# A change to a kernel

A Trainium2 kernel in raw Bass. Each change is traced through the code before it is run; then its result is given, and at the end why.

## The inputs

From the reference program:

~~~python
D_MODEL = 1024
BATCH = 1
SEQ = 256
DEPTH = 2
GRID_W = 64
N_MIXERS = 4
GROUP_WIDTH = D_MODEL // N_MIXERS
HEAD_DIM = 64
Q_BLOCK = 128
EPS = 1e-6
NA_HEADS = GROUP_WIDTH // HEAD_DIM
NA_WIN_ROWS = 8
NA_WIN_COLS = 16
DIFF_HEADS = GROUP_WIDTH // HEAD_DIM
DIFF_QK_DIM = HEAD_DIM // 2
DIFF_V_DIM = HEAD_DIM
GQA_HEADS = GROUP_WIDTH // HEAD_DIM
GQA_KV_HEADS = GQA_HEADS // 2
ROPE_THETA = 10000.0
MLA_HEADS = GROUP_WIDTH // HEAD_DIM
MLA_Q_LORA = GROUP_WIDTH
MLA_KV_LORA = GROUP_WIDTH // 2
MLA_NOPE_DIM = HEAD_DIM
MLA_ROPE_DIM = HEAD_DIM // 2
MLA_V_DIM = HEAD_DIM
D_FF = -(-8 * D_MODEL // (3 * 256)) * 256
IN_SIZES = (
    NA_HEADS * HEAD_DIM, NA_HEADS * HEAD_DIM, NA_HEADS * HEAD_DIM,
    DIFF_HEADS * 2 * DIFF_QK_DIM, DIFF_HEADS * 2 * DIFF_QK_DIM, DIFF_HEADS * DIFF_V_DIM,
    GQA_HEADS * HEAD_DIM, GQA_KV_HEADS * HEAD_DIM, GQA_KV_HEADS * HEAD_DIM,
    MLA_Q_LORA, MLA_KV_LORA, MLA_ROPE_DIM,
)
IN_WIDTH = sum(IN_SIZES)
A_HEADS = 8
TOP_K = 2
def setup_inputs(seed=0):
    out = dict(first_inputs(seed))
    for name, value in second_inputs(seed + 1).items():
        if name != "x":
            out[name + "_2"] = value
    return out
def setup_inputs(seed=0):
    import zlib
    import numpy as np
    out = dict(_drawn_inputs(seed))
    spreads = {}
    factors = {'gqa_q_norm': 4.39,
     'gqa_k_norm': 4.736,
     'mla_q_norm': 3.702,
     'ev_ckv_gain_2': 8.0,
     'ev_sinks_2': 64.0,
     'od_pe_k_2': 22.618,
     'od_pe_v_2': 4.062}
    for name, (base, spread) in spreads.items():
        noise = np.random.default_rng([zlib.crc32(name.encode()), seed]).standard_normal(out[name].shape)
        drawn = base * np.exp(spread * noise) if base else spread * noise
        out[name] = jnp.asarray(drawn.astype(out[name].dtype))
    for name, factor in factors.items():
        out[name] = (out[name] * factor).astype(out[name].dtype)
    return out
~~~

## The kernel

This version passes the check below. Parts that the changes do not touch are left out, as marked.

~~~python
import math
from contextlib import ExitStack, contextmanager
import numpy as np
import concourse.bass as bass
from concourse import mybir
F32 = mybir.dt.float32
U32 = mybir.dt.uint32
I32 = mybir.dt.int32
ALU = mybir.AluOpType
ACT = mybir.ActivationFunctionType
AX = mybir.AxisListType.X
P = 128
D = 1024
S = 256
# ... lines 15 to 36 left out
TILE = 32
FIRST = 3 * TILE
# ... lines 39 to 61 left out
    after = np.where(apart >= 0, f(0), f(NEG))
# ... lines 63 to 79 left out
class Lane:
# ... lines 81 to 98 left out
    def of(self, key, before=False):
        known = self.book["known"].get(key)
        if known is None:
            assert self.book["first"] or key[0] == "done", key
# ... lines 103 to 111 left out
    def own(self):
        sem, value = self.last or (self.landed, 16)
        if self.turn:
            return sem, self.turn[1] * self.book["step"].get((self.turn[0], sem.name), 0) + value
        return sem, value
    def back(self, what, n):
        if n < 0:
            return self.landed, 16
        if self.turn:
            first, last = self.book["span"].get((self.turn[0], what), (0, 0))
            if n < first:
                return self.of((*what, n + last + 1 - first), before=True)
# ... lines 124 to 140 left out
def plan(a):
# ... lines 142 to 145 left out
    def columns(w, width, k=KD, first=0):
        view = w.rearrange("(k p) c -> p k c", p=P)
        out = []
        for c0 in range(first, width, 512):
# ... lines 150 to 158 left out
    def stage(kind, **args):
        stages.append((kind, args))
# ... lines 161 to 166 left out
        groups, late = [], None
# ... lines 168 to 183 left out
    before = norm("pre", vec=a["pre_mix_norm"][0])
    for l in range(DEPTH):
        w_in = a["w_in"][l]
        stage("linear", lhs="hT", k=KD, blocks=columns(w_in, IN_W, first=1536), dst="proj", loose=True,
# ... lines 188 to 197 left out
        stage("linear", lhs="hT", k=KD, blocks=columns(w_in, 1024, first=512), dst="proj", loose=True)
# ... lines 199 to 204 left out
        stage("linear", lhs="hT", k=KD, blocks=columns(w_in, 1536, first=1024), dst="proj", loose=True)
        projected = len(stages) - 1
        preps, units, groups = [], [], []
# ... lines 208 to 213 left out
        groups.append(dict(slots=4, dv=HD, out=[(0, 4, "O", 0)]))
# ... lines 215 to 230 left out
        groups.append(dict(slots=4, dv=HD, out=[(0, 4, "O", 512)]))
# ... lines 232 to 240 left out
        groups.append(dict(slots=4, dv=HD, out=[(0, 4, "O", 768)]))
# ... lines 242 to 246 left out
        before = norm("rms2", vec=a["post_mix_norm"][l], vec2=a["pre_ffn_norm"][l])
# ... lines 248 to 273 left out
        groups = [dict(slots=2, dv=P, out=[(0, 2, "O", 256 * p)]) for p in range(2)]
# ... lines 275 to 290 left out
    preps, units, groups = [], [], []
# ... lines 292 to 303 left out
        groups.append(dict(slots=4, dv=HD, out=[(2 * m, 2, "O", 512 + 256 * m + P * g) for m in range(2)]))
# ... lines 305 to 309 left out
        groups.append(dict(slots=4, dv=HD, out=[(0, 4, "O", 256 * g)]))
# ... lines 311 to 314 left out
    before, _ = cross(0, layer_norm(0, 0, early=True))
    stage("ffn", groups=ffn(a["ff_w_gate_2"][0], a["ff_w_up_2"][0], a["ff_w_down_2"][0], D_FF), loose=True,
          turn=("X", before))
    before = layer_norm(0, 2)
# ... lines 319 to 324 left out
        stage("compress", n=n, w1=w1, w2=w2)
    stage("ended", preps=[dict(src="proj", pieces=[P * (2 * p + m) for m in range(2)], d=P, dst=("hT", 512 * p),
                               scale=HD ** -0.5) for p in range(4)])
    preps = [dict(src="proj", pieces=[1280, 1536], d=P, dst=("N", 1024), scale=1.0)]
    units, groups = [], []
    for p in range(8):
        tiles = [bias("causal", p + 8 * m) for m in range(2)]
        for branch in range(2):
            units.append(dict(needs=[0], group=p, dv=HD, causal=True, jobs=[
                dict(q=("hT", HD * m, HD, 256 * p), k=("N", HD * m, HD, 1024 + 256 * branch),
                     v=("proj", 1408 + 256 * branch + HD * m), slot=2 * m + branch, bias=tiles[m])
                for m in range(2)]))
        groups.append(dict(slots=4, dv=HD, gated=p))
    stage("attend", preps=preps, units=units, sets=groups, turn_at={11: (0, 4, 1), 15: (1, 5, 3)})
    attended = len(stages) - 1
    out(a["od_w_out_2"][0], [0, (2, 6, 5), 4, 1, 5, (3, 7, 7), 2, 6, 3, 7],
        waits={2: ("normed", attended, 5), 3: ("normed", attended, 7)})
    before, attended = cross(1, layer_norm(1, 0, early=True))
    stage("linear", lhs="hT", k=KD, blocks=columns(a["moe_w_router_2"][0], EXPERTS), dst="logits", loose=True,
          turn=("X", before), lead=1)
    stage("route", attended=attended, logits=len(stages) - 1, loose=True)
    per = D_EXP // 512
    flat = [{"w": 512} for _ in range(EXPERTS * per)]
    def gate_up(i):
        e, g = divmod(i, per)
        for key, name in (("gate", "moe_w_gate_2"), ("up", "moe_w_up_2")):
            flat[i][key] = block(a[name][0, e].rearrange("(k p) c -> p k c", p=P)[:, :, 512 * g:512 * g + 512], P, KD, 512)
    def lower(i):
        e, g = divmod(i, per)
        flat[i]["down"] = block(a["moe_w_down_2"][0, e, 512 * g:512 * g + 512, :].rearrange("(k p) c -> p k c", p=P),
                                P, 4, D)
    for q in range(0, len(flat) + 2, 2):
        for i in (q, q + 1):
            if i < len(flat):
                gate_up(i)
            if q:
                lower(i - 2)
    stage("first_slots", groups=flat)
# ... lines 363 to 369 stand in the diff
        if kind == "attend":
            units = args["units"]
            last = {j["bias"]: (n, m) for n, u in enumerate(units) for m, j in enumerate(u["jobs"])}
            for n, u in enumerate(units):
                u["first"] = n == 0 or units[n - 1]["group"] != u["group"]
                u["last"] = n == len(units) - 1 or units[n + 1]["group"] != u["group"]
                for m, j in enumerate(u["jobs"]):
                    j["bias_last"] = last[j["bias"]] == (n, m)
            args["prep_at"] = {}
            for m in range(len(args["preps"])):
                first = min(n for n, u in enumerate(units) if m in u["needs"])
                args["prep_at"].setdefault(max(first - 2, -1), []).append(m)
    return stages, blocks, biases, vectors
def build(nc, a, out, book, cut=None):
    stages, blocks, biases, vectors = plan(a)
    if cut is not None:
        stages = stages[:cut] + [("store_x", {})]
    expert_stages = [s for kind, s in stages if kind == "experts"]
    used_blocks = {b[0] for _, s in stages for b in s.get("blocks", [])}
    for _, s in stages:
        for g in s.get("groups", []):
            for x in (g if isinstance(g, list) else [g]):
                used_blocks |= {x["gate"], x["up"], x["down"]}
        used_blocks |= {s[k] for k in ("uk", "uv", "w1", "w2") if k in s}
    blocks = blocks[:max(used_blocks | {-1}) + 1]
    used_bias = {s["bias"] for _, s in stages if "bias" in s} | {j["bias"] for _, s in stages for u in s.get("units", []) for j in u["jobs"]}
    biases = biases[:max([b for b in used_bias if b is not None], default=-1) + 1]
    vectors = vectors[:max([s[k] for _, s in stages for k in ("vec", "vec2", "gain", "shift") if k in s], default=-1) + 1]
    with ExitStack() as ctx:
        def sb(name, shape, dt=F32):
            return ctx.enter_context(nc.sbuf_tensor(name, shape, dt))
        ps = {(r, n): ctx.enter_context(nc.psum_tensor(f"ps_{r}{n}", [P, 512], F32))
              for r, size in RINGS.items() for n in range(size)}
        book["sems"] = {}
        def sem(name):
            book["sems"][name] = ctx.enter_context(nc.semaphore(name))
            return book["sems"][name]
        a_full, a_free, d_full, d_free, s_full, s_free, x_full, x_free = (
            sem(n) for n in ("a_full", "a_free", "d_full", "d_free", "s_full", "s_free", "x_full", "x_free"))
# ... lines 409 to 419 left out
        dve_order, act_order, pool_order, exped, maxed = (
            sem(n) for n in ("dve_order", "act_order", "pool_order", "exped", "maxed"))
# ... lines 422 to 426 left out
        proj = sb("proj", [P, T, IN_W])
# ... lines 428 to 442 left out
        gate_t = sb("gate_t", [P, T, 48])
# ... lines 444 to 458 left out
        slot_row = window[:, 0:P]
        xs = [buf[:, 0:2 * KD * FIRST].rearrange("p (k s) -> p k s", k=KD) for buf in (
            hT[:, :, :].rearrange("p k s -> p (k s)"), N[:, :, :].rearrange("p t c -> p (t c)"))]
        pick2 = flat[:, 2048:2048 + 2 * T * FIRST].rearrange("p (t e s) -> p t e s", t=T, e=2)
        weigh2 = flat[:, 2560:2560 + 2 * T * FIRST].rearrange("p (t e s) -> p t e s", t=T, e=2)
# ... lines 464 to 466 left out
        gives = PR[0:FIRST, 0].rearrange("p a t s -> p (a t s)").rearrange("p (b e s) -> p b e s", b=2, e=2)
        hid_a = PT[:, 1, 0]
        hid_b = PT[:, 1, 1]
        place = small[:, 16:32].rearrange("p (t e) -> p t e", t=T)
# ... lines 471 to 533 left out
            return ps[r, n % RINGS[r]], n
        def emptied(lane, r, n):
            return lane.back(("free", r), n - RINGS[r])
        def leave(lane, n):
            lane.mark(("done", lane.name, n))
        def skewed(line, t):
            return bass.AP(line_d.tensor, line * P * 512 + 127 + P * (T - 1 - t), [[511, P], [1, S]])
        @block.sync
        def _(sp):
            lane = Lane(book, "sync", x_landed[0])
            for t in range(T):
                sp.dma_start(X[:, t, :], a["x"][0, t * P:(t + 1) * P, :]).then_inc(*lane.tick(x_landed[t], ("x", t), by=16))
                if t == 0:
                    sp.dma_start(vec[:, 0, :], vectors[0].unsqueeze(0).broadcast_to([P, D])).then_inc(
                        *lane.tick(first_vec_landed, ("vec", 0), by=16))
            def load(n, src):
                _, p, k, c = blocks[n]
                dst = slots[0:p, n % SLOTS, 0:k * c].rearrange("p (k c) -> p k c", k=k)
                with nc.allow_non_contiguous_dma(reason="narrow weights"):
                    sp.dma_start(dst, src).then_inc(*lane.tick(slot_landed[n % SLOTS], ("weights", n), by=16))
            for n in range(expert_stages[0]["first"] if expert_stages else len(blocks)):
                if n >= SLOTS:
                    sp.wait_ge(*lane.of(("used", n - SLOTS)))
                load(n, blocks[n][0])
            def expert(e, groups):
                gate, up, down = (w[0, bass.ds(e, 1)].rearrange("e (k p) c -> p (e k) c", p=P) for w in (
                    a["moe_w_gate_2"], a["moe_w_up_2"], a["moe_w_down_2"]))
                order = []
                for g, group in enumerate(groups):
                    c0 = 512 * g
                    order += [(group["gate"], gate[:, :, c0:c0 + 512]), (group["up"], up[:, :, c0:c0 + 512]),
                              (group["down"], down[:, 4 * g:4 * g + 4, :])]
                for n, src in sorted(order, key=lambda x: x[0]):
                    sp.wait_ge(*lane.back(("used",), n - SLOTS))
                    load(n, src)
            for s in expert_stages:
                for n in range(max(s["first"] - SLOTS, 0), s["first"]):
                    sp.wait_ge(*lane.of(("used", n)))
# ... lines 572 to 578 stand in the diff
                with sp.Else():
                    added = {sem.name: count for sem, count in lane.since(start)}
                    for n in range(s["first"] - SLOTS, s["first"]):
                        landed = slot_landed[n % SLOTS]
                        sp.wait_ge(*lane.of(("weights", n)))
                        sp.sem_inc(landed, added[landed.name])
            for t in range(T):
                for c in (0, 512):
                    sp.wait_ge(*lane.of(("last", t, c)))
                    sp.dma_start(out[0, t * P:(t + 1) * P, c:c + 512], X[:, t, c:c + 512]).then_inc(
                        *lane.tick(stored, ("stored",), by=16))
            sp.wait_ge(*lane.own())
        @block.gpsimd
        def _(pool):
            lane = Lane(book, "gpsimd", x_landed[0])
            with nc.allow_non_contiguous_dma(reason="small tables"):
                pool.dma_start(ident[:, :], a["c_ident"]).then_inc(*lane.tick(ident_landed, ("ident",), by=16))
                pool.wait_ge(*lane.of(("weights", 0)))
                for dst, src in ((onehot, a["c_bucket"]), (table, a["rel_table_2"]),
                                 (line_mask, a["c_line"].unsqueeze(0).broadcast_to([16, 2, 512])),
                                 (window[:, :], a["c_window"]),
                                 (rope_t[:, :, :, :, :].rearrange("p t a b c -> p t (a b c)"),
                                  a["c_rope"].rearrange("(t p) a b c -> p t (a b c)", p=P))):
                    pool.dma_start(dst, src).then_inc(*lane.tick(const_landed, ("const",), by=16))
                todo = []
                first_ffn = [kind for kind, _ in stages].index("ffn") if any(k == "ffn" for k, _ in stages) else -1
                for n, (kind, s) in enumerate(stages):
                    if n == first_ffn:
                        todo.append(("lines", n, None))
                    if kind == "small":
                        todo.append(("small", n, s["l"]))
                    if kind == "mem":
                        todo.append(("mem", n, None))
                    if kind == "latent_norm":
                        todo.append(("latent", n, None))
                    if kind == "compress":
                        todo.append(("pe", n, s["n"]))
                    for k in ("vec", "vec2", "gain", "shift"):
# ... lines 617 to 628 left out
                def tables():
                    for l in range(DEPTH):
# ... lines 631 to 633 left out
                        pool.wait_ge(*lane.own())
# ... lines 635 to 637 left out
                        pool.wait_ge(*lane.own())
                        pool.dma_start(table_d[l], padded.unsqueeze(1).broadcast_to([4 * NEAR, GRID_W, P])).then_inc(*lane.tick(table_stored, ("table_stored", l), by=16))
                    pool.wait_ge(*lane.of(("table_stored", DEPTH - 1)))
                for what, n, m in todo:
# ... lines 642 to 663 left out
                    elif what == "index":
                        pool.wait_ge(*lane.of(("done", "vector", stages[n][1]["attended"])))
                        pool.wait_ge(*lane.of(("done", "tensor", stages[n][1]["attended"])))
                        for dst, src in ((small[:, 0:8], spread(a["c_index"][0])), (slot_row, spread(a["c_slot"][0])),
# ... lines 668 to 682 left out
                    else:
# ... lines 684 to 688 left out
                        if kind == "na":
# ... lines 690 to 699 left out
                            pool.wait_ge(*lane.own())
# ... lines 701 to 711 left out
        def _(pe):
# ... lines 713 to 800 left out
            def attend(s, stage_n):
# ... lines 802 to 830 left out
                def values(u):
                    unit = units[u]
                    g, dv = unit["group"], unit["dv"]
                    if unit["first"]:
# ... lines 835 to 925 left out
            def down(group, n_group, pair, accs, first, final, tiles=range(T), ends=True):
                v = slot(group["down"])
                nf = group["w"] // P
                for f in range(nf):
                    if f % 2 == 0:
                        pe.wait_ge(*lane.of(("hidden", pair - (nf - 1) // 2 + f // 2)))
                    for t in tiles:
                        for half in range(2):
                            r, b, n = accs[t][half]
                            start, stop = first and f == 0, final and f == nf - 1
# ... lines 936 to 1050 left out
            def gather(g):
                pe.wait_ge(*lane.of(("picked", 2 * g)))
                for k0 in range(0, KD, 2):
                    b, n = bank(lane, "a")
                    pe.wait_ge(*emptied(lane, "a", n))
                    for k in range(k0, k0 + 2):
                        for t in range(T):
                            last = pe.matmul(b[:, (k - k0) * 2 * FIRST:(k - k0 + 1) * 2 * FIRST], X[:, t, k * P:(k + 1) * P],
                                             pick2[:, t].rearrange("p e s -> p (e s)"), start=(t == 0), stop=(t == T - 1))
                    last.then_inc(*lane.tick(a_full, ("full", "a", n), ("gathered", 2 * g), ("gathered", 2 * g + 1)))
            def turn_weights(g):
                pe.wait_ge(*lane.of(("weighed", g)))
                b, n = bank(lane, "a")
                pe.wait_ge(*emptied(lane, "a", n))
                for e in range(2):
                    for t in range(T):
                        last = pe.transpose(b[0:FIRST, (e * T + t) * P:(e * T + t + 1) * P], weigh2[:, t, e, :], ident[:, :])
                last.then_inc(*lane.tick(a_full, ("full", "a", n), ("weigh_turned", 2 * g), ("weigh_turned", 2 * g + 1)))
            def scatter(m):
                pe.wait_ge(*lane.of(("give", m)))
                pe.wait_ge(*lane.of(("y_e", m)))
                for t in range(T):
                    for half in range(2):
                        b, n = bank(lane, "s")
                        pe.wait_ge(*emptied(lane, "s", n))
                        pe.matmul(b[:, :], gives[:, m // 2 % 2, m % 2, t * P:(t + 1) * P],
                                  y_e[0:FIRST, 512 * half:512 * half + 512], start=True, stop=True).then_inc(
                            *lane.tick(s_full, ("full", "s", n), ("given", m)))
            def first_slots(groups):
                per = len(groups) // EXPERTS
                x_of = [xs[i // per // 2 % 2][:, :, i // per % 2 * FIRST:(i // per % 2 + 1) * FIRST] for i in range(len(groups))]
# ... lines 1082 to 1091 left out
                def down(i):
# ... lines 1093 to 1104 left out
                    for f in (0, 2):
                        first, final = at == 0 and f == 0, at == per - 1 and f == 2
                        for o in range(2):
                            for j, (c, half) in enumerate(((0, 0), (1, 0), (2, 0), (2, 1))):
                                last = pe.matmul(b0[TILE * j:TILE * j + TILE, :], mine(f + o, c),
                                                 v[:, f + o, 512 * half:512 * half + 512], start=(first and o == 0),
# ... lines 1111 to 1113 left out
                        for j, (c, o) in enumerate(((0, 0), (1, 0), (0, 1), (1, 1))):
                            last = pe.matmul(b1[TILE * j:TILE * j + TILE, :], mine(f + o, c), v[:, f + o, 512:1024],
                                             start=first, stop=final)
# ... lines 1117 to 1163 left out
            def expert(groups):
                m = state["pass"]
                state["pass"] += 1
                pe.wait_ge(*lane.of(("picked", m)))
# ... lines 1168 to 1226 left out
            for n, (kind, s) in enumerate(stages):
                ring_at[n] = dict(lane.ring)
                if kind == "lines":
                    pe.wait_ge(*lane.of(("const",)))
                    b, m = bank(lane, "d")
                    pe.wait_ge(*emptied(lane, "d", m))
                    pe.matmul(b[0:16, :], table, onehot, start=True, stop=True).then_inc(*lane.tick(d_full, ("full", "d", m)))
                elif kind in ("turn", "linear", "attend", "ffn", "index_scores", "latent_heads", "compress", "first_slots",
                              "experts", "ended") and not s.get("loose"):
                    pe.wait_ge(*lane.of(("done", "scalar", n - 1)))
                    pe.wait_ge(*lane.of(("done", "vector", n - 1)))
                    pe.wait_ge(*lane.of(("done", "gpsimd", n - 1)))
                for engine, before in s.get("after", []):
                    pe.wait_ge(*lane.of(("done", engine, before)))
                if kind == "turn":
                    turn(s)
                elif kind == "mem":
                    pe.wait_ge(*lane.of(("mem",)))
                    turn(dict(src="O", chunks=KD))
                elif kind == "linear":
                    if s["lhs"] == "memT":
                        pe.wait_ge(*lane.of(("memT",)))
                    linear(s, n)
                elif kind == "out":
                    out(s, n)
                elif kind == "attend":
                    attend(s, n)
                elif kind == "ffn":
                    ffn(s, n)
                elif kind == "index_scores":
                    index_scores(n)
                elif kind == "latent_heads":
                    latent_heads(s, n)
                elif kind == "compress":
                    compress(s, n)
                elif kind == "ended":
                    ended_branch(s, n)
                elif kind == "first_slots":
                    first_slots(s["groups"])
# ... lines 1266 to 1272 stand in the diff
                    with pe.Else():
                        pe.wait_ge(*before)
                        for sem, count in lane.since(start):
                            pe.sem_inc(sem, count)
                elif kind == "route":
                    route()
                leave(lane, n)
        @block.scalar
        def _(act):
            lane = Lane(book, "scalar", x_landed[0])
            state = {"pair": 0, "root": 0, "pass": 0, "e_group": 0}
            def root():
                r = state["root"]
                state["root"] += 1
                act.wait_ge(*lane.of(("variance", r)))
                w = book["width"].get(r, 1)
                act.activation(stat[:, 0:w], stat[:, 0:w], ACT.Sqrt).then_inc(*lane.tick(act_order, ("root", r)))
            def turn(s, *keys):
                dst = named[s["dst"]]
                for k0 in range(0, s["chunks"], 2):
                    b, n = bank(lane, "a")
                    act.wait_ge(*lane.of(("full", "a", n)))
                    w = min(2, s["chunks"] - k0)
                    act.activation(dst[:, k0:k0 + w, :].rearrange("p k s -> p (k s)"), b[:, 0:w * S], ACT.Copy).then_inc(*lane.tick(a_free, ("free", "a", n), *keys))
            def norm_roots(s):
                for _ in range(2 if s["mode"] == "rms2" else 1):
                    root()
            def turn_tile(s, stage_n, t):
                for k0 in (0, 4):
                    b, n = bank(lane, "s")
                    act.wait_ge(*lane.of(("full", "s", n)))
                    act.activation(hT[:, k0:k0 + 4, t * P:(t + 1) * P], b[:, :].rearrange("p (k s) -> p k s", k=4),
                                   ACT.Copy).then_inc(*lane.tick(a_free, ("free", "s", n), ("hT", stage_n, t)))
                norm_s = stages[s["turn"][1]][1]
                if t == 0 and not norm_s["early"]:
                    norm_roots(norm_s)
            def turned_out(chunks, *keys):
# ... lines 1310 to 1407 left out
            def gathered(g):
                for k0 in range(0, KD, 2):
                    b, n = bank(lane, "a")
                    act.wait_ge(*lane.of(("full", "a", n)))
                    act.activation(xs[g % 2][:, k0:k0 + 2, :].rearrange("p k s -> p (k s)"), b[:, 0:4 * FIRST],
                                   ACT.Copy).then_inc(*lane.tick(a_free, ("free", "a", n), ("xg", 2 * g), ("xg", 2 * g + 1)))
            def weights_turned(g):
# ... lines 1415 to 1418 left out
                act.activation(gives[:, g % 2].rearrange("p e s -> p (e s)"), b[0:FIRST, :], ACT.Copy).then_inc(
# ... lines 1420 to 1489 left out
            for n, (kind, s) in enumerate(stages):
                lane.ring.update(ring_at[n])
                if kind in ("turn", "linear", "attend", "ffn", "first_slots", "experts", "index_scores", "latent_heads",
# ... lines 1493 to 1524 left out
                            act.wait_ge(*lane.of(("indexed", h - 2)))
                        plain(SC[:, h % 2, :, 0:S], 512, P, ("relu", h), func=ACT.Relu, scale=HD ** -0.5)
                elif kind == "latent_heads":
                    plain(cT, S)
                    for pair in range(4):
                        if pair >= 2:
                            act.wait_ge(*lane.of(("latent_scored", pair - 2)))
                        plain(QK[0:HD, pair % 2, :, :].rearrange("p a n -> p (a n)"), 512, HD, ("latent_turned", pair))
                        plain(hT[:, 2 * pair:2 * pair + 2, :].rearrange("p k s -> p (k s)"), 512, scale=HD ** -0.5)
                    for t in range(T):
                        plain(VC[:, t, :], 512)
                elif kind == "gates":
                    act.wait_ge(*lane.own())
                    act.activation(gate_t[:, :, :], proj[:, :, 1792:1840], ACT.Exp, scale=-1.0).then_inc(*lane.tick(act_order, ("gate_exp",)))
                elif kind == "compress":
                    plain(QK[0:HD, 0, :, :].rearrange("p a n -> p (a n)"), 512, HD)
                    plain(PET, 32, HD, ("compress_turned", s["n"]))
                    act.wait_ge(*lane.of(("gelu_arg", s["n"])))
                    act.activation(GEL[:, 4, 0:2 * CMP], GEL[:, 3, 0:2 * CMP], ACT.Exp,
                                               scale=-2.0 * math.sqrt(2.0 / math.pi)).then_inc(*lane.tick(act_order, ("gelu_exp", s["n"])))
                    if s["n"] == 0:
                        b, m = bank(lane, "a")
                        act.wait_ge(*lane.of(("full", "a", m)))
                        for g in range(2):
                            act.activation(KC[HD * g:HD * g + HD, CMP * g:CMP * g + CMP],
                                           b[HD * g:HD * g + HD, CMP * g:CMP * g + CMP], ACT.Copy).then_inc(
                                *lane.tick(a_free, ("free", "a", m)))
                elif kind == "ended":
                    for m, item in enumerate(s["preps"]):
                        prepare(item, ("prep", n, m))
                    act.wait_ge(*lane.of(("ended_arg",)))
                    act.activation(cmp_sc, cmp_sc, ACT.Exp).then_inc(*lane.tick(act_order, ("ended_exp",)))
                    plain(PTC.rearrange("p k n -> p (k n)"), 512, 8 * CMP, ("ended_turned",))
                elif kind == "route":
                    act.wait_ge(*lane.of(("route_arg",)))
                    act.activation(route[:, 32:34], route[:, 32:34], ACT.Exp).then_inc(*lane.tick(act_order, ("route_exp",)))
                elif kind == "first_slots":
                    first_slots(s["groups"])
# ... lines 1563 to 1569 stand in the diff
                    with act.Else():
                        act.wait_ge(*before)
                        for sem, count in lane.since(start):
                            act.sem_inc(sem, count)
                leave(lane, n)
        @block.vector
        def _(dve):
            lane = Lane(book, "vector", x_landed[0])
            state = {"pair": 0, "root": 0, "group": 0, "pass": 0, "e_group": 0}
            def do(ins, *keys, sem=dve_order):
                ins.then_inc(*lane.tick(sem, *keys))
                dve.wait_ge(*lane.own())
            def post(ins, *keys, sem=dve_order):
                ins.then_inc(*lane.tick(sem, *keys))
            def start_root(width, source, scale, eps):
                r = state["root"]
                state["root"] += 1
                book["width"][r] = width
                do(dve.tensor_scalar(stat[:, 0:width], source, scale, eps, ALU.mult, ALU.add), ("variance", r))
                return r
            def end_root(width, r):
                dve.wait_ge(*lane.of(("root", r)))
                do(dve.reciprocal(stat[:, 0:width], stat[:, 0:width]))
            def inv_root(width, source, scale, eps):
                end_root(width, start_root(width, source, scale, eps))
            def squares(src, width, scratch):
                for t in range(T):
                    do(dve.tensor_tensor_reduce(scratch[:, t, 0:width], src[:, t, :], src[:, t, :], 1.0, 0.0,
                                                ALU.mult, ALU.add, stat[:, 32 + t:33 + t]))
            def use_vec(m):
                dve.wait_ge(*lane.of(("vec", m)))
                return vec[:, m % VEC_SLOTS, :]
            def norm(s, stage_n):
                mode = s["mode"]
                for t in range(T):
                    x, y = X[:, t, :], N[:, t, :]
                    tile = ("tile", stage_n, t)
                    mu = stat[:, 32:33]
# ... lines 1608 to 1612 left out
                    if mode in ("rms1", "rms2"):
# ... lines 1614 to 1620 left out
                        for (r, b, n), half in zip(accs, halves):
                            post(dve.scalar_tensor_tensor(y[:, half], b[:, :], stat[:, 0:1], w[:, half], ALU.mult, ALU.mult),
                                 ("free", r, n), ("vec_used", s["vec"]), sem=emptying[r])
                        dve.wait_ge(*lane.own())
# ... lines 1625 to 1644 left out
            def last_norm(s):
                g, shift = use_vec(s["gain"]), use_vec(s["shift"])
                dve.wait_ge(*lane.own())
# ... lines 1648 to 1654 left out
                for t in range(T):
                    for c in (0, 512):
                        o, x = O[:, t, c:c + 512], X[:, t, c:c + 512]
                        post(dve.scalar_tensor_tensor(x, o, stat[:, 32 + 2 * t:33 + 2 * t], g[:, c:c + 512],
                                                      ALU.subtract, ALU.mult), ("vec_used", s["gain"]))
                    end_root(1, r)
                    for c in (0, 512):
                        x = X[:, t, c:c + 512]
                        post(dve.scalar_tensor_tensor(x, x, stat[:, 0:1], shift[:, c:c + 512], ALU.mult, ALU.add),
                             ("vec_used", s["shift"]), ("last", t, c))
                    if t == 0:
                        dve.wait_ge(*lane.own())
# ... lines 1667 to 1729 left out
            def attend(s, stage_n):
# ... lines 1731 to 1733 left out
                def maxima(u):
                    unit = units[u]
                    for j, job in enumerate(unit["jobs"]):
                        b, n, r = score_bank[stage_n, u, j]
                        if job["bias"] is None:
                            dve.wait_ge(*lane.of(("full", r, n)))
                            post(dve.tensor_reduce(negmax[:, u % 4, j, :], b[:, :].rearrange("p (t k) -> p t k", t=T),
# ... lines 1741 to 1744 left out
                        if job.get("selected"):
                            for t in range(T):
                                keys = seen(unit, t)
                                ins = dve.tensor_tensor(tile[:, t, 0:keys], tile[:, t, 0:keys], score[:, t, 0:keys],
                                                        ALU.add)
                                post(ins)
                            dve.wait_ge(*lane.own())
                        dve.wait_ge(*lane.of(("full", r, n)))
                        for t in range(T):
# ... lines 1754 to 1758 left out
                            first = small[:, 136 + job["sink"]:137 + job["sink"]] if "sink" in job else 3e38
                            post(dve.tensor_tensor_reduce(got, got, tile[:, t, 0:keys], -1.0, first, ALU.add, ALU.min,
                                                          negmax[:, u % 4, j, t:t + 1]), *done, sem=maxed)
                    if "sink" in unit["jobs"][0]:
                        dve.wait_ge(*lane.own())
                        for j, job in enumerate(unit["jobs"]):
                            post(dve.tensor_scalar(sunk[:, u % 4, j, :], negmax[:, u % 4, j, :],
                                                   small[:, P + job["sink"]:P + job["sink"] + 1], None, ALU.add),
                                 ("sinks", stage_n, u))
                def normed(g):
# ... lines 1769 to 1783 left out
                    if "gated" in group:
                        p = group["gated"]
                        by2 = r.rearrange("p (t m s) -> p t m s", t=T, m=2)
                        gate = gate_t[:, :, :].rearrange("p t (m q b) -> p t m q b", m=2, b=3)[:, :, :, p, 1:3]
# ... lines 1788 to 1798 left out
                    for at, (s0, k, name, c) in enumerate(group["out"]):
                        o = named[name][:, :, c:c + k * dv].rearrange("p t (s c) -> p t s c", c=dv)
                        ins = dve.tensor_tensor(o, got[:, :, s0:s0 + k, :],
                                                by[:, :, s0:s0 + k].unsqueeze(3).broadcast_to([P, T, k, dv]), ALU.mult)
                        done = [("free", "x", n), ("normed", stage_n, g)] if at == len(group["out"]) - 1 else []
                        post(ins, *done, sem=x_free)
                def combine(l):
                    init = 0.8 - 0.6 * math.exp(-0.3 * l)
                    dve.wait_ge(*lane.of(("lambda_exp", l)))
                    dve.wait_ge(*lane.own())
# ... lines 1809 to 1840 left out
            def ended_branch(s):
# ... lines 1842 to 1854 left out
                gate = gate_t[:, :, :].rearrange("p t (m q b) -> p t q m b", m=2, b=3)[:, :, :, :, 0]
# ... lines 1856 to 1859 left out
                for t in range(T):
                    for c in range(2):
# ... lines 1862 to 1865 left out
                        post(dve.tensor_copy(o, b[:, :].rearrange("p (q m c) -> p q m c", q=4, m=2)), ("free", r, n),
                             sem=emptying[r])
            def select(s):
# ... lines 1869 to 1873 left out
                for t in range(T):
# ... lines 1875 to 1883 left out
                    do(dve.tensor_scalar(equal, score[:, t, :], stat[:, 15:16], None, ALU.is_equal))
# ... lines 1885 to 1888 left out
            def compress(s):
# ... lines 1890 to 1902 left out
                if s["n"] == 1:
                    b, n = bank(lane, "d")
                    dve.wait_ge(*lane.of(("full", "d", n)))
                    for t in range(T):
                        got = b[:, 240 * t:240 * t + 240].rearrange("p (n m q) -> p q m n", n=CMP, m=2)
                        late = ended[:, t, :].unsqueeze(1).unsqueeze(1).broadcast_to([P, 8, 2, CMP])
                        post(dve.tensor_tensor(cmp_bias[:, 240 * t:240 * t + 240].rearrange("p (q m n) -> p q m n", q=8, m=2),
# ... lines 1910 to 1928 left out
            def route_tokens(s):
                dve.wait_ge(*lane.of(("index",)))
                top = route[:, 0:16].rearrange("p (t e) -> p t e", t=T)
                where = route[:, 16:32].bitcast(U32).rearrange("p (t e) -> p t e", t=T)
                at = route[:, 40:56].rearrange("p (t e) -> p t e", t=T)
                second = route[:, 56:72].rearrange("p (t e) -> p t e", t=T)
                post(dve.memset(every, 1.0))
                for t in range(T):
                    dve.wait_ge(*lane.of(("lin", s["logits"], 0, t)))
                    do(dve.max(top[:, t, :], logits[:, t, :]))
                    do(dve.max_index(where[:, t, :], top[:, t, :], logits[:, t, :]))
                    do(dve.tensor_copy(at[:, t, :], where[:, t, :]))
                    do(dve.tensor_scalar(chosen[:, t, :], small[:, 0:8], at[:, t, 0:1], None, ALU.is_equal))
                    do(dve.tensor_scalar(second[:, t, :], small[:, 0:8], at[:, t, 1:2], None, ALU.is_equal))
                    do(dve.tensor_tensor(gate_t[:, t, 0:8], chosen[:, t, :], second[:, t, :], ALU.add))
                    do(dve.tensor_copy(gate_t[:, t, 8:16], chosen[:, t, :]))
                    do(dve.tensor_copy(chosen[:, t, :], gate_t[:, t, 0:8]), ("chosen",))
                do(dve.tensor_tensor(route[:, 32:34], top[:, :, 1], top[:, :, 0], ALU.subtract), ("route_arg",))
                do(dve.tensor_scalar(place, chosen, 1024.0, -1024.0, ALU.mult, ALU.add))
                b, n = bank(lane, "d")
                dve.wait_ge(*lane.of(("full", "d", n)))
                do(dve.tensor_tensor(place, place, b[:, 0:16].rearrange("p (t e) -> p t e", t=T), ALU.add))
                picks(0)
                do(dve.tensor_copy(loads[:, 0:EXPERTS], b[:, 16:24]))
                do(dve.tensor_reduce(loads[:, EXPERTS:EXPERTS + 1], b[:, 16:24], AX, ALU.max), ("free", "d", n),
                   ("loads", 0), sem=d_free)
                dve.wait_ge(*lane.of(("route_exp",)))
                do(dve.tensor_scalar(route[:, 34:36], route[:, 32:34], 1.0, None, ALU.add))
                do(dve.reciprocal(route[:, 34:36], route[:, 34:36]))
                do(dve.tensor_tensor(route[:, 36:38], route[:, 32:34], route[:, 34:36], ALU.mult))
                for t in range(T):
                    do(dve.tensor_scalar(second[:, t, :], second[:, t, :], route[:, 36 + t:37 + t], None, ALU.mult))
                    do(dve.scalar_tensor_tensor(gate_t[:, t, 0:8], gate_t[:, t, 8:16], route[:, 34 + t:35 + t],
                                                second[:, t, :], ALU.mult, ALU.add))
                weights(0)
                for t in range(T):
                    post(dve.tensor_scalar(O[:, t, :], X[:, t, :], ALPHA, None, ALU.mult))
            def picks(g):
                if g:
                    dve.wait_ge(*lane.of(("gathered", 2 * g - 1)))
# ... lines 1969 to 1984 stand in the diff
                b, n = bank(lane, "x")
                dve.wait_ge(*lane.of(("full", "x", n)))
                post(dve.tensor_copy(y_e[0:FIRST, 0:512], b[0:FIRST, :]), sem=x_free)
                post(dve.tensor_copy(y_e[64:FIRST, 512:1024], b[FIRST:P, :]), ("free", "x", n), sem=x_free)
                b, n = bank(lane, "x")
                dve.wait_ge(*lane.of(("upper", m)))
                dve.wait_ge(*lane.of(("full", "x", n)))
                post(dve.tensor_tensor(y_e[0:64, 512:1024], upper, b[0:64, :], ALU.add), ("free", "x", n), ("y_e", m),
                     ("summed", m), sem=x_free)
            def gather_out(m):
                for t in range(T):
                    for half in range(2):
                        b, n = bank(lane, "s")
                        dve.wait_ge(*lane.of(("full", "s", n)))
                        y = O[:, t, 512 * half:512 * half + 512]
                        dve.tensor_tensor(y, y, b[:, :], ALU.add).then_inc(
                            *lane.tick(s_free, ("free", "s", n)))
            def first_slots(groups):
                per = len(groups) // EXPERTS
                pairs = len(groups) // 2
                for q in range(pairs + 1):
                    i0, i1 = 2 * q, 2 * q + 1
                    for m in scattered_at(q, per):
                        gather_out(m)
                    for g in gathered_at(q, per):
                        picks(g)
                        weights(g)
                    if q < pairs:
                        if q:
                            dve.wait_ge(*lane.of(("hid_read", q - 1)))
                        b, n = bank(lane, "d")
                        dve.wait_ge(*lane.of(("silu_1", q)))
                        post(dve.tensor_tensor(hidden[96:P, 0, :], gated[96:P, 0, :], b[96:P, :], ALU.mult),
                             ("free", "d", n), sem=d_free)
                        b, n = bank(lane, "d")
                        post(dve.tensor_tensor(hidden[0:64, 0, :], gated[0:64, 0, :], b[0:64, :], ALU.mult),
                             ("free", "d", n), ("hid_a", q), sem=d_free)
                    if ended_at(i0 - 2, per):
                        outcome((i0 - 2) // per)
                    if q < pairs:
                        b, n = bank(lane, "s")
                        dve.wait_ge(*lane.of(("silu_2", q)))
                        post(dve.tensor_tensor(hidden[64:P, 1, :], gated[64:P, 1, :], b[64:P, :], ALU.mult))
                        post(dve.tensor_tensor(hidden[0:32, 1, :], gated[0:32, 1, :], b[0:32, :], ALU.mult),
# ... lines 2029 to 2033 left out
            def expert(groups, start, e):
# ... lines 2035 to 2038 left out
                for t in range(T):
                    at = place[:, t, bass.ds(e, 1)]
                    do(dve.tensor_scalar(pick[:, m % 2, t, :], slot_row, float(start), at, ALU.add, ALU.is_equal))
                    do(dve.tensor_scalar(weigh[:, m % 2, t, :], pick[:, m % 2, t, :], gate_t[:, t, bass.ds(e, 1)],
                                         None, ALU.mult), ("picked", m))
# ... lines 2044 to 2080 left out
            for n, (kind, s) in enumerate(stages):
# ... lines 2082 to 2100 left out
                elif kind == "mla_keys":
                    mla_keys()
                elif kind == "attend":
                    attend(s, n)
                elif kind == "latent_norm":
                    dve.wait_ge(*lane.of(("latent",)))
                    c = proj[:, :, 512:640]
                    squares(c, P, SQ[:, 0])
                    inv_root(T, stat[:, 32:34], 1.0 / P, LN_EPS)
                    for t in range(T):
                        do(dve.scalar_tensor_tensor(c[:, t, :], c[:, t, :], stat[:, t:t + 1], small[:, 0:P],
                                                    ALU.mult, ALU.mult))
                    for t in range(T):
                        do(dve.tensor_copy(O[:, t, 0:512].rearrange("p (q m c) -> p m q c", q=4, m=2),
                                           proj[:, t, 1224:1736].rearrange("p (m q c) -> p m q c", q=4, m=2)))
                    do(dve.tensor_scalar(proj[:, :, 1216:1224], proj[:, :, 1216:1224], 8 ** -0.5, None, ALU.mult))
                elif kind == "index_scores":
                    do(dve.memset(score, 0.0))
                    for h in range(8):
                        dve.wait_ge(*lane.of(("relu", h)))
                        for t in range(T):
                            do(dve.scalar_tensor_tensor(score[:, t, :], SC[:, h % 2, t, 0:S],
                                                        proj[:, t, 1216 + h:1217 + h], score[:, t, :],
                                                        ALU.mult, ALU.add), ("indexed", h))
                elif kind == "select":
                    select(s)
                elif kind == "gates":
                    dve.wait_ge(*lane.of(("gate_exp",)))
                    do(dve.tensor_scalar(gate_t[:, :, :], gate_t[:, :, :], 1.0, None, ALU.add))
                    do(dve.reciprocal(gate_t[:, :, :], gate_t[:, :, :]))
                elif kind == "compress":
                    compress(s)
                elif kind == "ended":
                    ended_branch(s)
                elif kind == "route":
                    route_tokens(s)
                elif kind == "ffn":
                    ffn(s["groups"])
# ... lines 2139 to 2145 stand in the diff
                    with dve.Else():
                        dve.wait_ge(*before)
                        for sem, count in lane.since(start):
                            dve.sem_inc(sem, count)
                leave(lane, n)
def new_book(old=None):
    old = old or {}
    return {"first": not old, "known": old.get("new", {}), "new": {}, "step": old.get("step_new", {}), "step_new": {},
            "span": old.get("span_new", {}), "span_new": {}, "width": old.get("width", {})}
def kernel(**inputs):
    import numpy as _np
    import concourse.bacc as _bacc
    from concourse import mybir as _mybir
    from concourse.bass_utils import run_bass_kernel_spmd as _run
    host = {k: _np.ascontiguousarray(v) for k, v in inputs.items()}
    host.update(shape_constants())
    book = None
    for _ in range(2):
        book = new_book(book)
        nc = _bacc.Bacc("TRN2", target_bir_lowering=False, num_devices=1)
        a = {k: nc.dram_tensor(f"in_{k}", v.shape, _mybir.dt.from_np(v.dtype), kind="ExternalInput").ap()
             for k, v in host.items()}
        out = nc.dram_tensor("out_0", (1, S, D), F32, kind="ExternalOutput").ap()
        build(nc, a, out, book)
    r = _run(nc, [{f"in_{k}": v for k, v in host.items()}], core_ids=[0])
    return r.results[0]["out_0"]
~~~

## The check

Each version is built for the chip and then run in the instruction-level simulator with its race detector on. The run must end, and the outputs must be finite and agree with the reference within bounds. A version can fail by a data race, a semaphore race, a deadlock, NaN or inf, wrong values, a read of memory that it has not written, or a refusal by the build. The simulator fills memory that was never written with NaN and refuses most reads of bytes that still belong to an earlier tile.

## Change 1, to the kernel above

~~~diff
--- before.py
+++ after.py
@@ -363,7 +363,7 @@
     first = len(blocks)
     groups = [ffn(a["moe_w_gate_2"][0, u // 2], a["moe_w_up_2"][0, u // 2], a["moe_w_down_2"][0, u // 2], D_EXP)
               for u in range(2 * BODY)]
-    stage("experts", groups=groups, first=first, starts=(FIRST, FIRST + P))
+    stage("experts", groups=groups, first=first, starts=(32 - P, P))
     stage("last_norm", gain=vector(a["ln_g_2"][1, 2]), shift=vector(a["ln_b_2"][1, 2]))
     stage("store_x")
     for kind, args in stages:
@@ -572,7 +572,7 @@
                 sp.wait_ge(*lane.of(("loads", 0)))
                 start = dict(lane.count)
                 n = sp.value_load(most, min_val=0, max_val=S)
-                with sp.If(n > FIRST):
+                with sp.If(n > 40):
                     with lane.loop(sp, 2) as e:
                         for groups in s["groups"]:
                             expert(e, groups)
@@ -1266,7 +1266,7 @@
                 elif kind == "experts":
                     start, before = dict(lane.count), lane.own()
                     tokens = pe.value_load(most, min_val=0, max_val=S)
-                    with pe.If(tokens > FIRST):
+                    with pe.If(tokens > 40):
                         with lane.loop(pe, 2) as e:
                             for groups in s["groups"]:
                                 expert(groups)
@@ -1563,7 +1563,7 @@
                 elif kind == "experts":
                     start, before = dict(lane.count), lane.own()
                     tokens = act.value_load(most, min_val=0, max_val=S)
-                    with act.If(tokens > FIRST):
+                    with act.If(tokens > 40):
                         with lane.loop(act, 2) as e:
                             for groups in s["groups"]:
                                 expert(groups)
@@ -1969,16 +1969,17 @@
                 for e in range(2):
                     for t in range(T):
                         m = 2 * g + e
-                        post(dve.tensor_scalar(pick2[:, t, e, :], slot_row[:, 0:FIRST], place[:, t, m:m + 1], None,
-                                               ALU.is_equal), ("picked", 2 * g), ("picked", 2 * g + 1))
+                        post(dve.tensor_scalar(pick2[:, t, e, :], slot_row[:, 0:FIRST], 32.0, place[:, t, m:m + 1],
+                                               ALU.add, ALU.is_equal), ("picked", 2 * g), ("picked", 2 * g + 1))
             def weights(g):
+                dve.wait_ge(*lane.own())
                 if g:
                     dve.wait_ge(*lane.of(("weigh_turned", 2 * g - 1)))
                 for e in range(2):
                     for t in range(T):
                         m = 2 * g + e
-                        post(dve.tensor_scalar(weigh2[:, t, e, :], slot_row[:, 0:FIRST], place[:, t, m:m + 1],
-                                               gate_t[:, t, m:m + 1], ALU.is_equal, ALU.mult), ("weighed", g))
+                        post(dve.tensor_scalar(weigh2[:, t, e, :], pick2[:, t, e, :],
+                                               gate_t[:, t, m:m + 1], None, ALU.mult), ("weighed", g))
             def outcome(m):
                 if m:
                     dve.wait_ge(*lane.of(("given", m - 1)))
@@ -2139,7 +2140,7 @@
                 elif kind == "experts":
                     start, before = dict(lane.count), lane.own()
                     tokens = dve.value_load(most, min_val=0, max_val=S)
-                    with dve.If(tokens > FIRST):
+                    with dve.If(tokens > 40):
                         with lane.loop(dve, 2) as e:
                             for first, groups in zip(s["starts"], s["groups"]):
                                 expert(groups, first, e)
~~~

### Trace

1. The diff, in order.
 - Plan: `starts` goes from (96, 224) to (32 - 128, 128) = (-96, 128). These are scalars for the vector engine's `expert`.
 - Sync, tensor, scalar and vector blocks: the branch threshold goes from `FIRST` = 96 to 40, at four places.
 - `picks`: the comparison becomes (`slot_row` + 32.0) == `place`, written to `pick2` [128, 2, 2, 96].
 - `weights`: a new `dve.wait_ge(*lane.own())`; the input becomes `pick2` in place of `slot_row` against `place`; the multiply by `gate_t` stays. It writes `weigh2`.
 No buffer, bank, shape, tag or semaphore is added.

2. Slot coverage. Before: `picks` takes places 0..95, the two passes of `expert` take 96..223 and 224..351. After: with `slot_row` holding consecutive integers 0..127, `picks` takes 32..127, pass one takes -96..31, pass two takes 128..255. The union is -96..255, with no place taken twice. If the table starts at 1 with inclusive ranks, all windows move by one together and still tile 1..256. The contents of `c_slot` are not printed, but both the old and new partitions rest on the same consecutive numbering.

3. Does the window -96..-1 catch a token that did not choose the expert? `place` is `chosen * 1024 - 1024` plus a rank from the matmul. For an unchosen token that is -1024 plus at most 256, so at most -768. The lowest value compared is -96, or -95. No match. Those 96 columns of `pick` are all zero, as were columns for 256..351 before, so they give zero gathered columns and zero weights.

4. Can the branch be skipped, losing places 0..31? `first_slots` no longer handles them, so a maximum load of 33 to 40, or below, would lose tokens. There are 256 tokens, and `chosen` is the sum of the top-one and top-two indicators, so 512 choices go to 8 experts (`small[:, 0:8]` as indices). The mean is 64, so the largest load is at least 64, and 64 > 40. The branch is taken on any input. Ties in the second index could matter only if both indices were equal, and `max_index` gives two positions. The threshold is always exceeded.

5. Do the four engines agree? Sync has `n > 40`; tensor, scalar and vector have `tokens > 40`. All load `most`, with bounds 0 and S. The gpsimd block shows no branch on this stage. An engine left at 96 would have split the run for a load between 41 and 96; none is left among the printed blocks.

6. The taken path itself. On the vector engine, `zip(s["starts"], s["groups"])` pairs two starts with the groups; the other engines walk `s["groups"]`. The number of starts is still 2, so passes and increments have unchanged counts. Whether the base run took this branch cannot be read off; the body of `Lane.loop` and most of the tensor-side `expert` are left out. The sync lines that print are coherent: `for n in range(max(s["first"] - SLOTS, 0), s["first"])` waits for every earlier slot's use, and inside, `lane.back(("used",), n - SLOTS)` guards each load. Nothing printed in that path depends on the value of the start except one addition.

7. Legality of the new operands. `picks` uses immediate 32.0, pointer scalar `place[:, t, m:m + 1]`, `ALU.add, ALU.is_equal`. `expert` already uses the same form with `float(start)` and a [P, 1] `at`. `float(-96)` is an fp32 immediate, and sums of these integers are exact in fp32. `weights` uses one pointer scalar and `None` with `ALU.mult`, the form used for `second[:, t, :]`.

8. Read after write of `pick2`. In `first_slots`, `picks(g)` posts four instructions, then `weights(g)` reads the result at once. The Trainium skill's VectorE page warns that the drain between two vector instructions does not make such a read safe without a semaphore. Is there one? The new first line of `weights` is `dve.wait_ge(*lane.own())`. The last tick is the fourth `post` on `dve_order`; its value counts every earlier increment of that semaphore, so all four writes have completed. For g = 0 in `route_tokens`, several `do` calls follow `picks(0)`, each waiting on itself, and the new wait repeats that. Closed for first, middle (g = 1, 2) and last (g = 3).

9. Could the new wait hang? It names increments of instructions already issued by the same engine. In `route_tokens` the previous `do` has already waited. In `first_slots` the four posts before it depend only on `("gathered", 2 * g - 1)`, which was waited on before. No cycle arises.

10. Is `pick2` overwritten too early? `pick2` holds `flat` columns 2048..2431, `weigh2` columns 2560..2943; they are disjoint. `picks(g + 1)` is the next printed writer, on the same strict-FIFO queue, after the wait on `gathered` for the tensor engine's read. The new hazard is the vector engine's own read in `weights(g)`, with a later write by itself. Between them stand the hidden multiplies of at least one `q`, with waits on `silu_1` and `silu_2`, and the vector reads are issued in order and drained before a following instruction starts. The tensor engine's `gather` reads concurrently with `weights`, which is read against read.

11. Values of `weigh2`. Before: (slot == place) times gate. Now: `pick2`, exactly 0 or 1, times gate. The result is the same product. The gate for g = 0 is final: `weights(0)` runs after the `scalar_tensor_tensor` that writes `gate_t[:, t, 0:8]`. In the `turn_weights` side, `("weigh_turned", 2 * g - 1)` is still waited on before `weigh2` is rewritten, since the new wait precedes it and replaces nothing.

12. Weighing up. The partition of slots tiles the whole range, the branch is always taken, the four conditions agree, and the added read of `pick2` is closed by `dve.wait_ge(*lane.own())`. The riskiest new access is that read in `weights`. The remaining doubt is the branch body, now always executed, whose lines are mostly left out and which the base input may not have run. The forecast is a pass.

Verdict before the run: it passes the check (chance of passing: 79 in 100).

### Result

The version passed the check.

## Why change 1 passed

A near version failed with a data race:

~~~text
RaceCondition: Single-core race (core 0)
READ(proj) without proper synchronization with prior op WRITE(proj) which is DVE instruction #1018, but this READ is only synchronized with DVE instructions through #1012.
Prior Instruction I-16092 : DVE TensorScalarPtr wait:S[a_full]>=285 out=[dt.float32@proj_set+2048:[[4928, 128], [1, 96]]] in=[dt.float32@window_set:[[256, 128], [1, 96]], 32, dt.float32@small_set+18:[[704, 128], [1, 1]]] op0=AluOpType.add reverse0=False op1=AluOpType.is_equal reverse1=False apply_transpose=False is_tensor_scalar_addr=False is_scalar_tensor_tensor=False is_tensor_tensor_scan=False negate_second_output=False  update:S[dve_order]++1
[cut]
~~~

From that version to this one:

~~~diff
--- before.py
+++ after.py
@@ -1973,4 +1973,5 @@
                                                ALU.add, ALU.is_equal), ("picked", 2 * g), ("picked", 2 * g + 1))
             def weights(g):
+                dve.wait_ge(*lane.own())
                 if g:
                     dve.wait_ge(*lane.of(("weigh_turned", 2 * g - 1)))
~~~

The place most likely to break is the new read in `weights`. It used to recompute the match from `slot_row` and `place`; now it reads `pick2[:, t, e, :]`, which `picks(g)` has just written by `post`, and `post` issues no wait. In `first_slots`, `weights(g)` follows `picks(g)` directly. The added `dve.wait_ge(*lane.own())` waits for the last tick of the four writes, on `dve_order`.

The near version lacks only that line. Its message names a DVE write to `proj+2048`, 96 wide, with immediate 32 and scalar `small_set+18`: the `picks` instruction for t=0, m=2, so g=1. A read is synchronized only through DVE #1012, while the write is #1018. The message cuts off the reader; it is likely the first `weights` instruction. For g=0, the `do` calls in `route_tokens` between `picks(0)` and `weights(0)` already wait.

The message reports a read that lacks synchronization with a posted vector write, which the check refuses. The VectorE page says the drain does not make a same-engine read-after-write safe, and that a semaphore or one intervening vector instruction removes the stale read it measured. Three instructions stand between this write and its likely reader, so neither the page nor this run shows that the chip would read stale data here.

The rest holds: the windows tile -96..255, unchosen places stay at or below -768, and 512 choices over 8 experts give a load of at least 64, above 40.

The trace in hindsight. The forecast was right. Step 8 decided it: it found the read after the four posts and closed it with `dve.wait_ge(*lane.own())`; the near version's message confirms this at g=1. Step 10 has one false claim: vector instructions are "drained before a following instruction starts". The VectorE page says a next op that is not held starts earlier, so the claim does not hold in general. The step's conclusion still stands: the tensor engine waits for the `hidden` multiplies after `weights(g)` (`hid_b`) before it posts `hid_read`, and the vector engine waits for that `hid_read` before `picks(g + 1)`. The other counts hold on recount: windows -96..31, 32..127 and 128..255, columns 2048..2431 and 2560..2943, load at least 64. Step 2 rested on unprinted `c_slot` contents and step 6 on a left-out branch body; the pass settles both for the simulator on this input.

To carry over. When an instruction is changed to reuse a result that the same vector engine has just posted, instead of recomputing it from older inputs, look for a semaphore wait between the write and the new read on every call path, since one path may be covered by other waits and another not.
